# A change to a kernel

A Trainium2 kernel in Tile for eight cores. Each change is traced through the code before it is run; then its result is given, and at the end why.

## The inputs

From the reference program:

~~~python
D_MODEL = 1024
BATCH = 1
SEQ = 512
DEPTH = 1
MLA_HEADS = 8
MLA_Q_RANK = 384
MLA_KV_RANK = 256
MLA_NOPE = 64
MLA_ROPE = 32
MLA_V = 64
ROPE_BASE = 10000.0
DIFF_HEADS = 4
DIFF_D = 64
IN_SPLITS = (MLA_Q_RANK, MLA_KV_RANK, MLA_ROPE,
             2 * DIFF_HEADS * DIFF_D, 2 * DIFF_HEADS * DIFF_D, DIFF_HEADS * 2 * DIFF_D)
IN_WIDTH = sum(IN_SPLITS)
IN_OFFSETS = tuple(int(v) for v in np.cumsum(IN_SPLITS)[:-1])
REL_BUCKETS = 32
REL_MAX_DIST = 128
MEM_LEN = 256
MEM_HEADS = 4
MEM_HEAD_DIM = D_MODEL // MEM_HEADS
D_FF = 2816
Q_BLOCK = 128
ALPHA = (2.0 * DEPTH) ** 0.25
BETA = (8.0 * DEPTH) ** -0.25
LN_EPS = 1e-5
RMS_EPS = 1e-6
kernel_name = "hybrid_mla_diffattn_macaron_deepnorm"
~~~

The reference program's inputs, by name, type and shape, before any split over the cores:

~~~text
x: bfloat16 [1, 512, 1024]
mem: bfloat16 [1, 256, 1024]
rel_bias: bfloat16 [32, 8]
ffn1_w1: bfloat16 [1, 1024, 2816]
ffn1_w3: bfloat16 [1, 1024, 2816]
ffn1_w2: bfloat16 [1, 2816, 1024]
ln1_g: bfloat16 [1, 1024]
ln1_b: bfloat16 [1, 1024]
w_in: bfloat16 [1, 1024, 2208]
q_norm_g: bfloat16 [1, 384]
kv_norm_g: bfloat16 [1, 256]
w_q_b: bfloat16 [1, 384, 768]
w_kv_b: bfloat16 [1, 256, 1024]
lam_q1: bfloat16 [1, 64]
lam_k1: bfloat16 [1, 64]
lam_q2: bfloat16 [1, 64]
lam_k2: bfloat16 [1, 64]
diff_norm_g: bfloat16 [1, 128]
w_gate: bfloat16 [1, 1024, 2048]
b_gate: bfloat16 [1, 2048]
w_up_mla: bfloat16 [1, 512, 1024]
w_up_diff: bfloat16 [1, 512, 1024]
w_o: bfloat16 [1, 1024, 1024]
ln2_g: bfloat16 [1, 1024]
ln2_b: bfloat16 [1, 1024]
mem_w_q: bfloat16 [1, 1024, 1024]
mem_w_kv: bfloat16 [1, 1024, 2048]
mem_w_o: bfloat16 [1, 1024, 1024]
ln3_g: bfloat16 [1, 1024]
ln3_b: bfloat16 [1, 1024]
ffn2_w1: bfloat16 [1, 1024, 2816]
ffn2_w3: bfloat16 [1, 1024, 2816]
ffn2_w2: bfloat16 [1, 2816, 1024]
ln4_g: bfloat16 [1, 1024]
ln4_b: bfloat16 [1, 1024]
~~~

## The kernel

This version passes the check below. Parts that the changes do not touch are left out, as marked.

~~~python
import math
import numpy as np
import concourse.bass as bass
from concourse import mybir
BF = mybir.dt.bfloat16
F16 = mybir.dt.float16
F32 = mybir.dt.float32
ALU = mybir.AluOpType
ACTF = mybir.ActivationFunctionType
AX = mybir.AxisListType
GROUPS = [list(range(8))]
SHARD = ("core_a", "core_b", "hbm")
# ... lines 13 to 35 left out
    same = (p[:, None] % 64 == p[None, :] % 64).astype(np.float32)
# ... lines 37 to 57 left out
def kernel(tc, ins, outs):
    nc = tc.nc
    out = outs[0]
    pe, dve, act, pool_e, sp = nc.tensor, nc.vector, nc.scalar, nc.gpsimd, nc.sync
    squares, ropeq, ropek, onehot, par = _tables()
    c_sq = nc.inline_tensor(squares, name="c_squares")
    c_rq = nc.inline_tensor(ropeq, name="c_ropeq")
# ... lines 65 to 67 left out
    pid = sp.partition_id()
    def gate(dmas, after):
        for d in dmas:
            tc.add_manual_dep(d.ins, after.ins.name,
                              mybir.DependencyInfo(mybir.DependencyClass.Sync, mybir.DependencyReason.DATA), reason="prefetch window")
# ... lines 73 to 77 left out
    ):
        def st(name, shape, dt, tag=None):
            return sb.tile(shape, dt, name=name, tag=tag or name)
        def pt(name, shape, bank, dt=F32):
            return ps.tile(shape, dt, name=name, tag=f"bank{bank}")
        def kk(j):
            return j // 2 + 4 * (j % 2)
# ... lines 85 to 96 left out
        sp.dma_start(out=sqf[:, 0:128], in_=c_sq[:, 0:128])
# ... lines 98 to 103 left out
        sp.dma_start(out=w2a[:, 0:2, :], in_=v2[0:256, :].rearrange("(k p) d -> p k d", p=128))
        sp.dma_start(out=w2a[0:96, 2, :], in_=v2[256:352, :])
        ohb = st("ohb", [33, 640], BF, tag="th0")
        pool_e.dma_start(out=ohb[:], in_=c_oh[:, :])
        relb = st("relb", [33, 1], BF)
        pool_e.memset(relb[:], NEG)
        pool_e.dma_start(out=relb[0:32, :], in_=ins["rel_bias"][:, :])
        pool_e.dma_start(out=sqf[:, 128:384], in_=c_sq[:, 128:384])
        jmb = st("jmb", [128, 256], BF)
        pool_e.dma_start(out=jmb[:], in_=c_sq[:, 384:640])
        gvec = st("gvec", [54, 128], BF)
        row = 0
        grow = {}
        for nm in ("ln1_g", "ln1_b", "ln2_g", "ln2_b", "ln3_g", "ln3_b", "q_norm_g", "kv_norm_g", "diff_norm_g"):
            n = ins[nm].shape[1] // 128
            pool_e.dma_start(out=gvec[row:row + n, :], in_=ins[nm][0].rearrange("(k p) -> k p", p=128))
            grow[nm] = row
            row += n
        lamv = st("lamv", [128, 4, 64], BF)
        for i, nm in enumerate(("lam_q1", "lam_k1", "lam_q2", "lam_k2")):
            pool_e.dma_start(out=lamv[:, i, :], in_=ins[nm][0:1, :].broadcast_to([128, 64]))
        mems = st("mems", [128, 2, 1024], BF, tag="wA")
        sp.dma_start(out=mems[:], in_=ins["mem"][0].rearrange("(t p) d -> p t d", p=128))
        wmk = st("wmk", [128, 8, 128], BF, tag="r1")
        wmv = st("wmv", [128, 8, 128], BF, tag="r2")
        wmkv_v = ins["mem_w_kv"][0].rearrange("(k p) f -> p k f", p=128)
        sp.dma_start(out=wmk[:], in_=wmkv_v[:, :, bass.ds(pid * 128, 128)])
        sp.dma_start(out=wmv[:], in_=wmkv_v[:, :, bass.ds(pid * 128 + 1024, 128)])
# ... lines 132 to 135 left out
        def bias_table():
            for i in range(2):
                gps = pt(f"gps{i}", [1, 320], 6 + i)
                pe.matmul(gps[:], lhsT=relb[:], rhs=ohb[:, i * 320:(i + 1) * 320], start=True, stop=True)
                dve.tensor_copy(gsb[:, i * 320:(i + 1) * 320], gps[:])
            sp.dma_start(out=gdr[:], in_=gsb[:])
            base_loads()
        xown = st("xown", [128, 512], BF)
        x_rows = ins["x"][0, bass.ds(pid * 64, 64), :]
        winc = st("winc", [128, 8, 672], BF)
        win_v = ins["w_in"][0].rearrange("(k p) f -> p k f", p=128)
        wqk = st("wqk", [128, 8, 128], BF)
        wvd = st("wvd", [128, 8, 128], BF)
        wqb = st("wqb", [128, 3, 96], BF)
        wkvb = st("wkvb", [128, 2, 128], BF)
        rqt = st("rqt", [128, 512], F32)
        rkt = st("rkt", [128, 64], F32)
        part = st("part", [128, 2], F32)
        def base_loads():
            sp.dma_start(out=xown[0:64, :], in_=x_rows[:, 0:512])
            sp.dma_start(out=xown[64:128, :], in_=x_rows[:, 512:1024])
# ... lines 157 to 168 stand in the diff
        def bulk(out_ap, in_ap, after=None):
            d = sp.dma_start(out=out_ap, in_=in_ap)
            if len(paced) >= 3:
                gate([d], paced[-3])
            if after is not None:
                gate([d], after)
            paced.append(d)
        def bulk_sq(name, v, tag, after=None):
            w = st(name, [128, 8, 1024], BF, tag=tag)
            for k in range(8):
                bulk(w[:, k, :], v[:, k, :], after)
            return w
        idb = st("idb", [128, 128], BF)
        dve.tensor_copy(idb[:], sqf[:, 0:128])
        idh = st("idh", [128, 128], F16)
        dve.tensor_copy(idh[:], sqf[:, 0:128])
# ... lines 185 to 187 left out
        dve.tensor_scalar(out=alh[:, 0, :], in0=sqf[:, 0:128], scalar1=a_hi, scalar2=None, op0=ALU.mult)
        dve.tensor_scalar(out=alh[:, 1, :], in0=sqf[:, 0:128], scalar1=a_lo, scalar2=None, op0=ALU.mult)
        avg = sqf[:, 128:256]
        dif = sqf[:, 256:384]
        wps = pt("wps", [128, 512], 0)
# ... lines 193 to 195 left out
        pool_e.memset(bg[:], 0.0)
        pool_e.dma_start(out=bg[0:1, :], in_=ins["b_gate"][0:1, :])
        ones1 = st("ones1", [128, 64], BF)
        pool_e.memset(ones1[:], 0.0)
        pool_e.memset(ones1[0:1, :], 1.0)
        onesd = st("onesd", [128, 128], BF)
        pool_e.memset(onesd[:], 1.0 / 128)
        onesh = st("onesh", [128, 128], F16)
        pool_e.memset(onesh[:], 1.0)
# ... lines 205 to 209 left out
        def x_chunk(k):
            tp = pt(f"xtp{k}", [128, 4, 128], 6 + k % 2, BF)
# ... lines 212 to 222 left out
        def ffn(rhs, w13, w2, nm, cc, sems, rcv, before=None):
            hp = [[pt(f"{nm}h{m}{i}", [128, 512], 2 * m + i) for i in range(2)] for m in range(3)]
            for ks in (range(0, 4), range(4, 8)):
                order = [(k, m) for k in ks for m in range(3)] if ks[0] == 0 else [(k, m) for m in range(3) for k in ks]
                for k, m in order:
                    if before is not None:
                        before(k, m)
                    o, n = MS[m]
                    for i in range(2):
                        pe.matmul(hp[m][i][0:n, :], lhsT=w13[:, k if nm == "f1" else kk(k), i, o:o + n], rhs=rhs(k),
                                  start=k == 0, stop=k == 7)
            aT = st(nm + "aT", [128, 3, 512], BF, tag="aT")
            sl = st(nm + "sl", [128, 3, 512], BF, tag="sl")
            for m in range(3):
                n = MS[m][1]
                act.activation(sl[0:n, m, :], hp[m][0][0:n, :], ACTF.Silu)
                dve.tensor_tensor(out=aT[0:n, m, :], in0=hp[m][1][0:n, :], in1=sl[0:n, m, :], op=ALU.mult)
            outs_ = []
            for q, (c0, w) in enumerate(PIECES):
                snd = st(f"{nm}snd{q}", [128, 8, w], BF, tag=f"snd{q}")
                per = 512 // w
                for g in range(0, 8 // per, 2):
                    ops = [pt(f"{nm}o{q}{g + e}", [128, per, w], (6, 7)[e] if q == 2 else (2, 3)[e] if q == 1 else (6, 7, 0, 1)[g + e]) for e in range(2)]
                    for ms in ((0, 1), (2,)):
                        for e, op in enumerate(ops):
                            for s in range(per):
                                t0 = (per * (g + e) + s) * 64
                                for m in ms:
                                    n = MS[m][1]
                                    for h in range(2):
                                        pe.matmul(op[h * 64:(h + 1) * 64, s, :], lhsT=aT[0:n, m, t0:t0 + 64],
                                                  rhs=w2[0:n, m, h * 512 + c0:h * 512 + c0 + w],
                                                  start=m == 0 and s == 0, stop=m == 2, skip_group_check=True)
                    for e, op in enumerate(ops):
                        dst = snd[:, per * (g + e):per * (g + e + 1), :]
                        if e == 0:
                            act.activation(dst, op[:], ACTF.Copy, scale=0.5)
                        else:
                            dve.tensor_scalar(out=dst, in0=op[:], scalar1=0.5, scalar2=None, op0=ALU.mult)
                inc = cc.remote_dma_broadcast_einops(rcv[q][:], snd[:], remote_sem=sems[q], rearrange="R p S f -> S p R f")
                cc.wait_inc(sems[q], inc, acquire=[rcv[q][:]])
        half = st("halfc", [128, 1], F32)
        dve.memset(half[:], -0.5)
        warm_count = [0]
        def keep_warm(n):
            if n:
                wps = pt(f"wps{warm_count[0]}", [128, 512], 0)
# ... lines 270 to 299 stand in the diff
            tps = [pt(nm + f"tp{i}", [128, 2, 128], 6 + i, F16) for i in range(2)]
            hT = st(nm + "hT", [128, 8, 64], F16)
            for b in range(4):
                pe.transpose(tps[b // 2][:, b % 2, :], xh[:, b * 128:(b + 1) * 128], idh[:])
            for b in range(4):
                for h in range(2):
                    k = b + 4 * h
                    j = 2 * b + h
                    src = tps[b // 2][:, b % 2, h * 64:(h + 1) * 64]
                    g = gT[:, gi + k:gi + k + 1]
                    bb = gT[:, bi + k:bi + k + 1]
                    if b < 2:
                        dve.tensor_scalar(out=hT[:, j, :], in0=src, scalar1=g, scalar2=bb, op0=ALU.mult, op1=ALU.add)
                    else:
                        act.activation(hT[:, j, :], src, ACTF.Identity, bias=bb, scale=g)
            return hT
        def residual(yt, hT):
            for q in range(2):
                for b in (2 * q, 2 * q + 1):
                    for a in range(2):
                        for h in range(2):
                            pe.matmul(yt[q][h * 64:(h + 1) * 64, (b % 2) * 128:(b % 2) * 128 + 128],
                                      lhsT=hT[:, 2 * b + h, :], rhs=alh[:, a, :],
                                      start=b % 2 == 0 and a == 0, stop=False, skip_group_check=True)
        def reduce8(yt, rcv):
            for q, (c0, w) in enumerate(PIECES):
                for r in range(8):
                    pe.matmul(yt[c0 // 256][:, c0 % 256:c0 % 256 + w], lhsT=idb[:], rhs=rcv[q][:, r, :], start=False, stop=r == 7, skip_group_check=True)
# ... lines 328 to 331 left out
        def side():
            gtp = pt("gtp", [128, 54], 7, BF)
            pe.transpose(gtp[:], gvec[:], idb[0:54, 0:54])
            dve.tensor_copy(gT[:], gtp[:])
            dve.tensor_scalar(out=dgs[:], in0=gT[:, grow["diff_norm_g"]:grow["diff_norm_g"] + 1], scalar1=0.8, scalar2=None, op0=ALU.mult)
            dve.tensor_tensor(out=lt[:, 0, :], in0=lamv[:, 0, :], in1=lamv[:, 1, :], op=ALU.mult)
            dve.tensor_tensor(out=lt[:, 1, :], in0=lamv[:, 2, :], in1=lamv[:, 3, :], op=ALU.mult)
            dve.tensor_reduce(out=ls[:], in_=lt[:], op=ALU.add, axis=AX.X)
        def x_ahead(k, m):
            if (k, m) == (3, 2):
                bias_table()
            if (k, m) == (4, 2):
                side()
            if m != 0:
                return
            for c in ((0, 1) if k == 0 else (k + 1, k + 2) if k in (1, 3, 5) else ()):
# ... lines 348 to 362 stand in the diff
            mkb = jmb[:, 128:256]
            y1 = [pt(f"y1{q}", [128, 256], 4 + q)[:] for q in range(2)]
            for q in range(2):
                for a in range(2):
                    pe.matmul(y1[q], lhsT=alh[:, a, :], rhs=xown[:, q * 256:(q + 1) * 256], start=a == 0, stop=False, skip_group_check=True)
            mT = st("mT", [128, 8, 256], BF, tag="wg0")
            for t in range(2):
                tp = pt(f"mtp{t}", [128, 8, 128], 0 + t, BF)
                for k in range(8):
                    pe.transpose(tp[:, k, :], mems[:, t, k * 128:(k + 1) * 128], idb[:])
                if t == 0:
                    dve.tensor_copy(mT[:, :, t * 128:(t + 1) * 128], tp[:])
# ... lines 375 to 397 stand in the diff
            cpb = pt("cpb", [128, 384], 3)
            for j in range(8):
                pe.matmul(cpa[0:64, 0:384], lhsT=h1T[:, j, :], rhs=winc[:, kk(j), 0:384], start=j == 0, stop=j == 7)
                pe.matmul(cpb[64:128, 0:288], lhsT=h1T[:, j, :], rhs=winc[:, kk(j), 384:672], start=j == 0, stop=j == 7)
            scr = st("scr", [128, 384], BF)
            ss = st("ss", [128, 1], F32)
            act.activation(scr[0:64, :], cpa[0:64, :], ACTF.Square, scale=384 ** -0.5, accum_out=ss[0:64, :])
            cn = st("cn", [128, 384], F16)
            dve.memset(cn[64:128, 256:320], 0.0)
            kr1 = st("kr1", [128, 32], F32)
            kr2 = st("kr2", [128, 32], F32)
            dve.tensor_tensor(out=kr1[64:128, :], in0=cpb[64:128, 256:288], in1=rkt[64:128, 0:32], op=ALU.mult)
            dve.tensor_tensor(out=kr2[64:128, 0:16], in0=cpb[64:128, 272:288], in1=rkt[64:128, 32:48], op=ALU.mult)
            dve.tensor_tensor(out=kr2[64:128, 16:32], in0=cpb[64:128, 256:272], in1=rkt[64:128, 48:64], op=ALU.mult)
# ... lines 412 to 436 stand in the diff
            cT = st("cT", [128, 384], F16)
            dve.tensor_copy(cT[:], ctp[:].rearrange("p a b -> p (a b)"))
            inc = cc.remote_dma_broadcast_einops(cA[:].rearrange("p r j t -> p r (j t)"), cT[:],
                                                 remote_sem=cc.sems[5], repeat="R p f -> S p R f")
            c_sent = cc.last_trigger
            cc.wait_inc(cc.sems[5], inc, acquire=[cA[:]])
            inc = cc.remote_dma_broadcast_einops(kvA[:], mkv[:], remote_sem=cc.sems[6], repeat="R p f -> S p R f")
            cc.wait_inc(cc.sems[6], inc, acquire=[kvA[:]])
        wq = st("wq", [128, 3, 128], F16)
        wk = st("wk", [128, 2, 128], F16)
        for b in range(3):
            g = gT[:, grow["q_norm_g"] + b:grow["q_norm_g"] + b + 1]
            pool_e.tensor_scalar(out=wq[:, b, 0:96], in0=wqb[:, b, :], scalar1=g, scalar2=None, op0=ALU.mult)
            pool_e.tensor_scalar(out=wq[:, b, 96:112], in0=wqb[:, b, 80:96], scalar1=g, scalar2=None, op0=ALU.mult)
            pool_e.tensor_scalar(out=wq[:, b, 112:128], in0=wqb[:, b, 64:80], scalar1=g, scalar2=None, op0=ALU.mult)
        for b in range(2):
            g = gT[:, grow["kv_norm_g"] + b:grow["kv_norm_g"] + b + 1]
            pool_e.tensor_scalar(out=wk[:, b, :], in0=wkvb[:, b, :], scalar1=g, scalar2=None, op0=ALU.mult)
        wu = st("wu", [128, 8, 1024], BF, tag="wA")
        for i, nm in enumerate(("w_up_mla", "w_up_diff")):
            v = ins[nm][0].rearrange("(k p) f -> p k f", p=128)
            for k in range(4):
                bulk(wu[:, 4 * i + k, :], v[:, k, :], c_sent)
        sq_v = {nm: ins[nm][0].rearrange("(k p) f -> p k f", p=128) for nm in ("w_o", "mem_w_q", "mem_w_o")}
        wo = bulk_sq("wo", sq_v["w_o"], "wB")
        wmq = bulk_sq("wmq", sq_v["mem_w_q"], "wg1")
        w13b, w2b, vs, v2 = ffn_tiles("ffn2")
        def load_ffn2():
            for i in range(2):
                for k0 in range(0, 8, 2):
                    bulk(w13b[:, k0:k0 + 2, i, :], vs[i][:, k0:k0 + 2, :])
            bulk(w2b[:, 0:2, :], v2[0:256, :].rearrange("(k p) d -> p k d", p=128))
            bulk(w2b[0:96, 2, :], v2[256:352, :])
        g4 = st("g4", [128, 2, 512], BF)
# ... lines 471 to 484 stand in the diff
                n = self.n
                self.m = st(self.nm + "nm", [128, 1], F32, tag=f"nm{self.idx % 2}")
                dve.tensor_reduce(out=self.m[:], in_=self.s[:, 0:n], op=ALU.max, axis=AX.X, negate=True)
            def soft(self):
                n = self.n
# ... lines 490 to 503 stand in the diff
                    act.copy(self.pT[:, 0:self.n], self.tp[:, 0:self.n])
                else:
                    dve.tensor_copy(self.pT[:, 0:self.n], self.tp[:, 0:self.n])
            def out(self):
                i = self.i
                op = pt(self.nm + "o", [128, 128], self.obank)
                for b in range(i + 1):
# ... lines 511 to 517 stand in the diff
            pe.matmul(qps[0:64, :], lhsT=wqk[:, kk(j), 0:64], rhs=hAj(j), start=j == 0, stop=j == 7)
            pe.matmul(kps[64:128, :], lhsT=wqk[:, kk(j), 64:128], rhs=hAj(j), start=j == 0, stop=j == 7)
        act.activation(dq[0:64, :], qps[0:64, :], ACTF.Copy, scale=0.125)
        dve.tensor_copy(dk[0:64, :], kps[64:128, :])
        vps = pt("vps", [128, 4, 128], 1)
        def values(ts):
# ... lines 524 to 530 stand in the diff
        rD = st("rD", [128, 8, 64], F16)
        oM = st("oM", [128, 8, 64], F16)
        rM = st("rM", [128, 8, 64], F16)
        mq = st("mq", [128, 512], F16)
        mk = st("mk", [128, 512], F16)
        vM = st("vM", [128, 4, 128], F16)
        def diff_bias(sp_, i, n):
            pe.matmul(sp_[:, 0:n], lhsT=jb, rhs=hank[:, 512 - n:512], start=False, stop=True, skip_group_check=True)
        def causal(sp_, i, n):
            pe.matmul(sp_[:, i * 128:n], lhsT=idb[:], rhs=mkb, start=False, stop=True, skip_group_check=True)
        def mla_qk():
            pool_e.tensor_copy(mk[64:128, :].rearrange("p (r t) -> p r t", r=8), cA[64:128, :, 5, :])
            qp = pt("qp", [128, 512], 2)
            for b in range(3):
                pe.matmul(qp[:], lhsT=wq[:, b, :], rhs=cA[:, :, 2 * b, :], start=b == 0, stop=b == 2)
            kp = pt("kp", [128, 512], 3)
            for b in range(2):
                pe.matmul(kp[:], lhsT=wk[:, b, :], rhs=cA[:, :, 2 * b + 1, :], start=b == 0, stop=b == 1)
            return qp, kp
        def mla_v():
            vmp = pt("vmp", [128, 4, 64], 1)
            for t in range(4):
                for b in range(2):
                    for h in range(2):
                        pe.matmul(vmp[h * 64:(h + 1) * 64, t, :], lhsT=cA[:, 2 * t + h, 2 * b + 1, :], rhs=wk[:, b, 64:128], start=b == 0, stop=b == 1)
            return vmp
# ... lines 557 to 566 stand in the diff
            U[1].scores()
# ... lines 568 to 596 stand in the diff
                    U[t - 1].out()
                    if t - 1 in (3, 7):
                        r, o, i = (rD, oD, 0) if t - 1 == 3 else (rM, oM, 1)
                        inc = cc.remote_dma_broadcast_einops(r[:], o[:], remote_sem=cc.sems[i], rearrange="R p S f -> S p R f")
                        cc.wait_inc(cc.sems[i], inc, acquire=[r[:]])
# ... lines 602 to 608 stand in the diff
            residual(y2, h1T)
# ... lines 610 to 619 stand in the diff
                dve.tensor_scalar(out=odg[:, a, :], in0=idh[:], scalar1=ors[:, a:a + 1], scalar2=None, op0=ALU.mult)
                pe.matmul(orb[:, a * 128:(a + 1) * 128], lhsT=onesh[:], rhs=odg[:, a, :], start=True, stop=True)
            odn = st("odn", [128, 4, 64], F16)
            dve.scalar_tensor_tensor(out=odn[:].rearrange("p a b -> p (a b)"), in0=od[:].rearrange("p a b -> p (a b)"), scalar=dgs[:],
                                     in1=orb[:], op0=ALU.mult, op1=ALU.mult)
            omp = st("omp", [128, 4, 64], F16)
            dve.tensor_tensor(out=omp[:], in0=rM[:, 0::2, :], in1=rM[:, 1::2, :], op=ALU.add)
            zs = []
            for i, src in ((1, odn), (0, omp)):
                yp = pt(f"up{i}", [128, 512], 6 + i)
                for b in range(4):
# ... lines 631 to 645 stand in the diff
            for b in range(4):
                for i, z in enumerate(zs):
                    pe.matmul(ztp[b // 2][:, (b % 2) * 128:(b % 2) * 128 + 128], lhsT=z[:, b * 128:(b + 1) * 128], rhs=idh[:],
                              start=i == 0 and b % 2 == 0, stop=i == 1, skip_group_check=True)
            dve.tensor_scalar(out=zf[:, 0:256], in0=ztp[0][:], scalar1=0.5, scalar2=None, op0=ALU.mult)
            act.activation(zf[:, 256:512], ztp[1][:], ACTF.Copy, scale=0.5)
# ... lines 652 to 666 stand in the diff
            ml = st("ml", [128, 2], F32)
            mrl = st("mrl", [128, 2], F32)
            mpT = st("mpT", [128, 2, 2, 128], F16)
            moT = st("moT", [128, 8, 64], F16)
            dg = [st(f"mdg{a}", [128, 128], F16) for a in range(2)]
            for a in range(2):
                msp = pt(f"msp{a}", [128, 256], (1, 0)[a])
                for c in range(2):
                    for h in range(2):
                        m = 2 * (2 * a + h) + c
                        pe.matmul(msp[h * 64:(h + 1) * 64, :], lhsT=mqT[:, m, :], rhs=kvA[:, m, 0:256], start=c == 0, stop=c == 1)
                dve.tensor_reduce(out=mnm[:, a:a + 1], in_=msp[:], op=ALU.max, axis=AX.X, negate=True)
                act.activation(mp[:, a, :], msp[:], ACTF.Exp, bias=mnm[:, a:a + 1], scale=1.0, accum_out=ml[:, a:a + 1])
            residual(y3, h2T)
            for a in range(2):
                dve.reciprocal(out=mrl[:, a:a + 1], in_=ml[:, a:a + 1])
                dve.tensor_scalar(out=dg[a][:], in0=idh[:], scalar1=mrl[:, a:a + 1], scalar2=None, op0=ALU.mult)
                mtp = pt(f"mtp_{a}", [128, 2, 128], 2 + a)
# ... lines 685 to 693 stand in the diff
                    hd = m // 2
                    for c in range(2):
                        pe.matmul(mop[:, m % 4, :], lhsT=kvA[:, m, 256 + c * 128:256 + (c + 1) * 128],
                                  rhs=mpT[:, a, c, (hd % 2) * 64:(hd % 2) * 64 + 64], start=c == 0, stop=c == 1)
                if a == 0:
                    dve.tensor_copy(moT[:, 0:4, :], mop[:])
                else:
                    act.copy(moT[:, 4:8, :], mop[:])
            project(y3, moT, wmo, lambda j: j)
            wsil = st("wsil", [128, 1], F32)
            act.activation(wsil[:], half[:], ACTF.Silu)
# ... lines 705 to 711 stand in the diff
            xo2 = st("xo2", [128, 512], BF, tag="th1")
            xo3 = st("xo3", [128, 512], BF)
            reduce8(y4, rcv2)
            mean, rstd, nmr = norm(y4, "l4")
            dve.tensor_scalar(out=xo[:, 0:256], in0=y4[0], scalar1=mean, scalar2=rstd[:], op0=ALU.subtract, op1=ALU.mult)
            act.activation(xo[:, 256:512], y4[1], ACTF.Identity, bias=nmr[:], scale=rstd[:])
            for q in range(2):
                s = slice(q * 256, q * 256 + 256)
                dve.tensor_tensor(out=xo2[:, s], in0=xo[:, s], in1=g4[:, 0, s], op=ALU.mult)
                dve.tensor_tensor(out=xo3[:, s], in0=xo2[:, s], in1=g4[:, 1, s], op=ALU.add)
                inc = cc.remote_dma_broadcast_einops(oA[:, q], xo3[:, s], remote_sem=cc.sems[7 + q], repeat="R p f -> S p R f")
                cc.wait_inc(cc.sems[7 + q], inc, acquire=[oA[:, q]])
        ov = out[0].rearrange("(r t) (h q c) -> h q t r c", r=8, h=2, q=2)
        for q in range(2):
            sp.dma_start(out=ov[0, q], in_=oA[0:64, q])
            act.dma_start(out=ov[1, q], in_=oA[64:128, q])
~~~

## The check

Each version is built for the chip and then run in the instruction-level simulator with its race detector on. The run must end, and the outputs must be finite and agree with the reference within bounds. A version can fail by a data race, a semaphore race, a deadlock, NaN or inf, wrong values, a read of memory that it has not written, or a refusal by the build. The simulator fills memory that was never written with NaN and refuses most reads of bytes that still belong to an earlier tile. Tile gives a tile its slot at its first write; tiles of one tag take their slots in the order in which the code first writes them, while other ready work may be reordered; a deadlock over slots is found when the kernel is built. The race detector takes semaphore waits and drains, with what follows from them, as order. Queue order serves between TensorE's matmuls and transposes, except in the row-tile case below; on another engine it does not order a compute instruction's write after an earlier compute instruction's read, whatever the distance. It also counts as data races, when nothing orders them, two engines on one PSUM bank and 32-partition quadrant, reads included; two matmuls from different row tiles of one tiling mode into one bank and quadrant; and two Pool instructions in which different Q7 cores both read or both write the same 16 partitions, the cores being counted from each operand's start partition. A wait on an engine's compute instruction covers its earlier compute instructions. Most reads of SBUF or PSUM bytes last written under another tensor's name are refused, padding included.

## Change 1, to the kernel above

~~~diff
--- before.py
+++ after.py
@@ -157,12 +157,6 @@
             for k0 in range(0, 8, 2):
                 sp.dma_start(out=winc[:, k0:k0 + 2, :], in_=win_v[:, k0:k0 + 2, 0:672])
             sp.dma_start(out=hank[:], in_=bass.AP(tensor=g0.tensor, offset=g0.offset, ap=[[1, 128], [1, 512]]))
-            sp.dma_start(out=wqk[:, :, 0:64], in_=win_v[:, :, bass.ds(pid * 64 + 672, 64)])
-            sp.dma_start(out=wqk[:, :, 64:128], in_=win_v[:, :, bass.ds(pid * 64 + 1184, 64)])
-            sp.dma_start(out=wvd[:], in_=win_v[:, :, bass.ds((pid // 2) * 128 + 1696, 128)])
-            sp.dma_start(out=wqb[:], in_=ins["w_q_b"][0].rearrange("(k p) f -> p k f", p=128))
-            sp.dma_start(out=wkvb[:], in_=ins["w_kv_b"][0].rearrange("(k p) f -> p k f", p=128))
-            sp.dma_start(out=rqt[64:128, :], in_=c_rq[:, :])
             sp.dma_start(out=rkt[64:128, :], in_=c_rk[bass.ds(pid * 64, 64), :])
             sp.dma_start(out=part[:], in_=c_par[bass.ds(pid, 1), :, :].rearrange("o p t -> (o p) t"))
         paced = []
@@ -270,30 +264,28 @@
                 warm_count[0] += 1
                 for _ in range(n):
                     pe.matmul(wps[:], lhsT=idb[:], rhs=warm[:], start=True, stop=True)
-        def norm(ys, nm, warm_n=0):
+        def norm(ys, nm, fill=(lambda: None, lambda: None)):
             bs = st(nm + "bs", [128, 2, 6], F32, tag="bs")
             for q in range(2):
                 dve.bn_stats(out=bs[:, q, :], in_=ys[q])
-            keep_warm(warm_n // 2)
+            fill[0]()
             mv = st(nm + "mv", [128, 2], F32, tag="mv")
             dve.bn_aggr(out=mv[:], in_=bs[:].rearrange("p a b -> p (a b)"))
             sp_ = pt(nm + "sps", [128, 4], 6)
             pe.matmul(sp_[:, 0:2], lhsT=avg, rhs=mv[:], start=True, stop=True)
             pe.matmul(sp_[:, 2:3], lhsT=dif, rhs=mv[:, 0:1], start=True, stop=True)
-            keep_warm(warm_n)
+            fill[1]()
             s3 = st(nm + "s3", [128, 4], F32, tag="s3")
             dve.tensor_copy(s3[:, 0:3], sp_[:, 0:3])
             var = st(nm + "var", [128, 1], F32, tag="var")
             dve.scalar_tensor_tensor(out=var[:], in0=s3[:, 2:3], scalar=s3[:, 2:3], in1=s3[:, 1:2], op0=ALU.mult, op1=ALU.add)
-            ve = st(nm + "ve", [128, 1], F32, tag="ve")
-            pool_e.tensor_scalar(out=ve[:], in0=var[:], scalar1=1e-5, scalar2=None, op0=ALU.add)
             rstd = st(nm + "rstd", [128, 1], F32, tag="rstd")
-            pool_e.tensor_tensor(out=rstd[:], in0=ve[:], in1=half[:], op=ALU.pow)
+            dve.tensor_scalar(out=rstd[:], in0=var[:], scalar1=1e-5, scalar2=-0.5, op0=ALU.add, op1=ALU.pow)
             nmr = st(nm + "nmr", [128, 1], F32, tag="nmr")
             dve.scalar_tensor_tensor(out=nmr[:], in0=s3[:, 0:1], scalar=-1.0, in1=rstd[:], op0=ALU.mult, op1=ALU.mult)
             return s3[:, 0:1], rstd, nmr
-        def ln_T(ys, nm, gi, bi):
-            mean, rstd, nmr = norm(ys, nm, 6)
+        def ln_T(ys, nm, gi, bi, fill=None):
+            mean, rstd, nmr = norm(ys, nm, fill or (lambda: keep_warm(2), lambda: keep_warm(5)))
             xh = st(nm + "xh", [128, 512], F16, tag="xh")
             dve.tensor_scalar(out=xh[:, 0:256], in0=ys[0], scalar1=mean, scalar2=rstd[:], op0=ALU.subtract, op1=ALU.mult)
             act.activation(xh[:, 256:512], ys[1], ACTF.Identity, bias=nmr[:], scale=rstd[:])
@@ -348,15 +340,16 @@
                 x_chunk(c)
         rcv1 = receivers("f1")
         kvA = st("kvA", [128, 8, 512], F16, tag="big_a")
-        hA = st("hA", [128, 2, 8, 4, 64], F16, tag="wB")
+        hA = [st(f"hA{i}", [128, 8, 4, 64], F16, tag=("wB", "big_c")[i]) for i in range(2)]
         cA = st("cA", [128, 8, 6, 64], F16)
         def send_h(cc, dst, hT, sems):
-            for i in range(2):
-                inc = cc.remote_dma_broadcast_einops(dst[:, i].rearrange("p r j t -> p r (j t)"),
-                                                     hT[:, 4 * i:4 * i + 4, :].rearrange("p j t -> p (j t)"),
+            for i, d in enumerate(dst):
+                j0, n = (0, dst[0].shape[2]) if i == 0 else (dst[0].shape[2], d.shape[2])
+                inc = cc.remote_dma_broadcast_einops(d[:].rearrange("p r j t -> p r (j t)"),
+                                                     hT[:, j0:j0 + n, :].rearrange("p j t -> p (j t)"),
                                                      remote_sem=sems[i], repeat="R p f -> S p R f")
-                cc.wait_inc(sems[i], inc, acquire=[dst[:, i]])
-        with tc.collective(replica_groups=GROUPS, shared_outs=[r[:] for r in rcv1] + [hA[:], cA[:], kvA[:]], sems=7) as cc:
+                cc.wait_inc(sems[i], inc, acquire=[d[:]])
+        with tc.collective(replica_groups=GROUPS, shared_outs=[r[:] for r in rcv1] + [h[:] for h in hA] + [cA[:], kvA[:]], sems=7) as cc:
             ffn(lambda k: xT[:, k, :], w13a, w2a, "f1", cc, cc.sems[0:3], rcv1, before=x_ahead)
             p_sent = cc.last_trigger
             jb = jmb[:, 0:128]
@@ -375,23 +368,31 @@
                 else:
                     act.copy(mT[:, :, t * 128:(t + 1) * 128], tp[:])
             mkv = st("mkv", [128, 512], F16)
-            mvp = pt("mvp", [128, 2, 128], 3)
-            for t in range(2):
-                for k in range(8):
-                    pe.matmul(mvp[:, t, :], lhsT=mT[:, k, t * 128:(t + 1) * 128], rhs=wmv[:, k, :], start=k == 0, stop=k == 7)
-            dve.tensor_copy(mkv[:, 256:512], mvp[:].rearrange("p a b -> p (a b)"))
-            mkp = pt("mkp", [128, 256], 2)
-            for k in range(8):
-                pe.matmul(mkp[:], lhsT=wmk[:, k, :], rhs=mT[:, k, :], start=k == 0, stop=k == 7)
-            act.copy(mkv[:, 0:256], mkp[:])
             le = st("le", [128, 2], F32)
             act.activation(le[:], ls[:], ACTF.Exp)
+            wg_v = ins["w_gate"][0].rearrange("(k p) f -> p k f", p=128)
+            gate([sp.dma_start(out=wqk[:, :, 0:64], in_=win_v[:, :, bass.ds(pid * 64 + 672, 64)])], p_sent)
+            gate([sp.dma_start(out=wqk[:, :, 64:128], in_=win_v[:, :, bass.ds(pid * 64 + 1184, 64)])], p_sent)
+            gate([sp.dma_start(out=wvd[:], in_=win_v[:, :, bass.ds((pid // 2) * 128 + 1696, 128)])], p_sent)
+            gate([sp.dma_start(out=wqb[:], in_=ins["w_q_b"][0].rearrange("(k p) f -> p k f", p=128))], p_sent)
+            gate([sp.dma_start(out=wkvb[:], in_=ins["w_kv_b"][0].rearrange("(k p) f -> p k f", p=128))], p_sent)
+            gate([sp.dma_start(out=rqt[64:128, :], in_=c_rq[:, :])], p_sent)
+            wg = [None, bulk_sq("wg1", wg_v[:, :, 1024:2048], "wg1", p_sent)]
+            reduce8(y1, rcv1)
+            def mem_values():
+                mvp = pt("mvp", [128, 2, 128], 3)
+                for t in range(2):
+                    for k in range(8):
+                        pe.matmul(mvp[:, t, :], lhsT=mT[:, k, t * 128:(t + 1) * 128], rhs=wmv[:, k, :], start=k == 0, stop=k == 7)
+                act.copy(mkv[:, 256:512], mvp[:].rearrange("p a b -> p (a b)"))
+            def mem_keys():
+                mkp = pt("mkp", [128, 256], 2)
+                for k in range(8):
+                    pe.matmul(mkp[:], lhsT=wmk[:, k, :], rhs=mT[:, k, :], start=k == 0, stop=k == 7)
+                act.copy(mkv[:, 0:256], mkp[:])
+            h1T = ln_T(y1, "l1", grow["ln1_g"], grow["ln1_b"], (mem_values, mem_keys))
             nlam = st("nlam", [128, 1], F32)
             dve.scalar_tensor_tensor(out=nlam[:], in0=le[:, 1:2], scalar=-0.2, in1=le[:, 0:1], op0=ALU.add, op1=ALU.subtract)
-            wg_v = ins["w_gate"][0].rearrange("(k p) f -> p k f", p=128)
-            wg = [None, bulk_sq("wg1", wg_v[:, :, 1024:2048], "wg1", p_sent)]
-            reduce8(y1, rcv1)
-            h1T = ln_T(y1, "l1", grow["ln1_g"], grow["ln1_b"])
             send_h(cc, hA, h1T, cc.sems[3:5])
             wg[0] = bulk_sq("wg0", wg_v[:, :, 0:1024], "wg0", cc.last_trigger)
             cpa = pt("cpa", [128, 384], 2)
@@ -412,25 +413,24 @@
             act.activation(scr[64:128, 0:256], cpb[64:128, 0:256], ACTF.Square, scale=256 ** -0.5, accum_out=ss[64:128, :])
             for i in range(2):
                 dve.tensor_tensor(out=cn[64:128, 320 + 32 * i:352 + 32 * i], in0=kr1[64:128, :], in1=kr2[64:128, :], op=ALU.add)
-            se = st("se", [128, 1], F32)
-            pool_e.tensor_scalar(out=se[:], in0=ss[:], scalar1=1e-6, scalar2=None, op0=ALU.add)
             rc = st("rc", [128, 1], F32)
-            pool_e.tensor_tensor(out=rc[:], in0=se[:], in1=half[:], op=ALU.pow)
+            dve.tensor_scalar(out=rc[:], in0=ss[:], scalar1=1e-6, scalar2=-0.5, op0=ALU.add, op1=ALU.pow)
             dve.tensor_scalar(out=cn[0:64, 0:384], in0=cpa[0:64, 0:384], scalar1=rc[0:64, :], scalar2=None, op0=ALU.mult)
             act.activation(cn[64:128, 0:256], cpb[64:128, 0:256], ACTF.Copy, scale=rc[64:128, :])
             th = [None, None]
-            def gate_unit(i):
-                gp = pt(f"gate{i}", [128, 512], (1, 0)[i])
-                for j in range(8):
+            def gate_part(i, gp, j0, j1):
+                for j in range(j0, min(j1, 8)):
                     for h in range(2):
                         pe.matmul(gp[h * 64:(h + 1) * 64, :], lhsT=h1T[:, j, :], rhs=wg[i][:, kk(j), h * 512:(h + 1) * 512], start=j == 0, stop=False)
+                if j1 <= 8:
+                    return
                 for h in range(2):
                     c0 = i * 1024 + h * 512
                     pe.matmul(gp[h * 64:(h + 1) * 64, :], lhsT=ones1[:], rhs=bg[:, c0:c0 + 512], start=False, stop=True)
                 t = st(f"th{i}", [128, 512], F32)
                 act.activation(t[:], gp[:], ACTF.Tanh, scale=0.5)
                 th[i] = t
-            gate_unit(1)
+            gate_part(1, pt("gate1", [128, 512], 1), 0, 9)
             ctp = pt("ctp", [128, 3, 128], 1, F16)
             for b in range(3):
                 pe.transpose(ctp[:, b, :], cn[:, b * 128:(b + 1) * 128], idh[:])
@@ -471,14 +471,14 @@
         for i, nm in enumerate(("ln4_g", "ln4_b")):
             for h in range(2):
                 sp.dma_start(out=g4[h * 64:(h + 1) * 64, i, :], in_=ins[nm][0:1, h * 512:(h + 1) * 512].broadcast_to([64, 512]))
-        S_BANKS = (4, 5, 0)
+        S_BANKS = (4, 5)
         class Unit:
             def __init__(self, n_, nm, i, qT, kT, vv, extra, dst, obank):
                 self.idx, self.nm, self.i, self.qT, self.kT, self.vv, self.extra, self.dst, self.obank = n_, nm + str(i), i, qT, kT, vv, extra, dst, obank
                 self.n = (i + 1) * 128
             def scores(self):
                 i, n = self.i, self.n
-                self.s = pt(self.nm + "s", [128, 512], S_BANKS[self.idx % 3])
+                self.s = pt(self.nm + "s", [128, 512], S_BANKS[self.idx % 2])
                 pe.matmul(self.s[:, 0:n], lhsT=self.qT[:, i * 128:(i + 1) * 128], rhs=self.kT[:, 0:n], start=True, stop=False, skip_group_check=True)
                 self.extra(self.s, i, n)
             def peak(self):
@@ -490,14 +490,15 @@
                 self.p = st(self.nm + "p", [128, 512], F16, tag=f"p{self.idx % 2}")
                 self.l = st(self.nm + "l", [128, 1], F32, tag=f"l{self.idx % 2}")
                 act.activation(self.p[:, 0:n], self.s[:, 0:n], ACTF.Exp, bias=self.m[:], scale=1.0, accum_out=self.l[:])
-            def scale(self):
+            def rescale(self):
                 rl = st(self.nm + "rl", [128, 1], F32, tag=f"rl{self.idx % 2}")
                 dve.reciprocal(out=rl[:], in_=self.l[:])
-                dg = st(self.nm + "dg", [128, 128], F16, tag=f"dg{self.idx % 2}")
-                dve.tensor_scalar(out=dg[:], in0=idh[:], scalar1=rl[:], scalar2=None, op0=ALU.mult)
+                self.dg = st(self.nm + "dg", [128, 128], F16, tag=f"dg{self.idx % 2}")
+                dve.tensor_scalar(out=self.dg[:], in0=idh[:], scalar1=rl[:], scalar2=None, op0=ALU.mult)
+            def turn(self):
                 self.tp = pt(self.nm + "tp", [128, 512], 6 + self.idx % 2)
                 for b in range(self.i + 1):
-                    pe.matmul(self.tp[:, b * 128:(b + 1) * 128], lhsT=self.p[:, b * 128:(b + 1) * 128], rhs=dg[:], start=True, stop=True)
+                    pe.matmul(self.tp[:, b * 128:(b + 1) * 128], lhsT=self.p[:, b * 128:(b + 1) * 128], rhs=self.dg[:], start=True, stop=True)
             def flip(self):
                 self.pT = st(self.nm + "pT", [128, 512], F16, tag=f"pT{self.idx % 2}")
                 if self.i == 2:
@@ -511,7 +512,7 @@
                     pe.matmul(op[:], lhsT=self.vv[:, b, :], rhs=self.pT[:, b * 128:(b + 1) * 128], start=b == 0, stop=b == i)
                 act.copy(self.dst[:, 2 * i:2 * i + 2, :].rearrange("p s t -> p (s t)"), op[:])
         def hAj(j):
-            return hA[:, j // 4, :, j % 4, :]
+            return hA[j // 4][:, :, j % 4, :]
         qps = pt("qps", [128, 512], 2)
         kps = pt("kps", [128, 512], 3)
         for j in range(8):
@@ -524,7 +525,7 @@
             for t in ts:
                 for j in range(8):
                     for h in range(2):
-                        pe.matmul(vps[h * 64:(h + 1) * 64, t, :], lhsT=hA[:, j // 4, 2 * t + h, j % 4, :], rhs=wvd[:, kk(j), :], start=j == 0, stop=j == 7)
+                        pe.matmul(vps[h * 64:(h + 1) * 64, t, :], lhsT=hA[j // 4][:, 2 * t + h, j % 4, :], rhs=wvd[:, kk(j), :], start=j == 0, stop=j == 7)
         values((0, 1))
         vD = st("vD", [128, 4, 128], F16)
         oD = st("oD", [128, 8, 64], F16)
@@ -557,10 +558,10 @@
         units = [Unit(e, "d", i, dq, dk, vD, diff_bias, oD, 2) for e, i in enumerate((3, 2, 1, 0))]
         units += [Unit(4 + e, "m", i, mq, mk, vM, causal, oM, 3 - 2 * (e % 2)) for e, i in enumerate((3, 2, 1, 0))]
         od = st("od", [128, 4, 64], F32)
-        hB = st("hB", [128, 2, 8, 4, 64], F16, tag="winc")
+        hB = [st("hB0", [128, 8, 2, 64], F16, tag="cA"), st("hB1", [128, 8, 6, 64], F16, tag="winc")]
         rcv2 = receivers("f2")
         oA = st("oA", [128, 2, 8, 256], BF, tag="big_b")
-        with tc.collective(replica_groups=GROUPS, shared_outs=[rD[:], rM[:], hB[:], oA[:]] + [r[:] for r in rcv2], sems=9) as cc:
+        with tc.collective(replica_groups=GROUPS, shared_outs=[rD[:], rM[:], hB[0][:], hB[1][:], oA[:]] + [r[:] for r in rcv2], sems=9) as cc:
             U = units
             N = len(U)
             U[0].scores()
@@ -568,29 +569,33 @@
             U[0].peak()
             U[0].soft()
             values((2, 3))
-            qp, kp = mla_qk()
+            gp0 = pt("gate0", [128, 512], 0)
             for t in range(N + 1):
+                if t < N:
+                    U[t].rescale()
+                if t + 2 < N:
+                    U[t + 2].scores()
+                if t < N:
+                    U[t].turn()
+                if t == 0:
+                    qp, kp = mla_qk()
                 if t + 1 < N:
                     U[t + 1].peak()
                     U[t + 1].soft()
                 if t == 0:
                     act.copy(vD[:], vps[:])
-                if t < N:
-                    U[t].scale()
-                if t == 0:
                     act.copy(mk[0:64, :], kp[0:64, :])
-                    act.activation(mq[0:64, :], qp[0:64, :], ACTF.Copy, scale=96 ** -0.5)
-                if t + 2 < N:
-                    U[t + 2].scores()
-                if t == 0:
-                    vmp = mla_v()
                 if t < N:
                     U[t].flip()
                 if t == 0:
+                    vmp = mla_v()
+                if t == 1:
                     dve.tensor_tensor(out=mq[64:128, :], in0=qp[64:128, :], in1=rqt[64:128, :], op=ALU.mult)
-                if t == 1:
+                    act.activation(mq[0:64, :], qp[0:64, :], ACTF.Copy, scale=96 ** -0.5)
                     for i in range(2):
                         act.activation(vM[:, :, i * 64:i * 64 + 64], vmp[:], ACTF.Copy, scale=part[:, i:i + 1])
+                if t >= 4:
+                    gate_part(0, gp0, (t - 4) * 2, (t - 4) * 2 + 2)
                 if t == N:
                     dve.scalar_tensor_tensor(out=od[:], in0=rD[:, 1::2, :], scalar=nlam[:], in1=rD[:, 0::2, :], op0=ALU.mult, op1=ALU.add)
                 if t >= 1:
@@ -602,7 +607,6 @@
             m_sent = cc.last_trigger
             osq = st("osq", [128, 256], BF)
             act.activation(osq[:], od[:].rearrange("p a b -> p (a b)"), ACTF.Square)
-            gate_unit(0)
             wmo = bulk_sq("wmo", sq_v["mem_w_o"], "wg0")
             load_ffn2()
             y2 = [pt(f"y2{q}", [128, 256], 4 + q)[:] for q in range(2)]
@@ -610,10 +614,8 @@
             oss = pt("oss", [128, 2], 2)
             for a in range(2):
                 pe.matmul(oss[:, a:a + 1], lhsT=osq[:, a * 128:(a + 1) * 128], rhs=onesd[:, 0:1], start=True, stop=True)
-            ove = st("ove", [128, 2], F32)
-            dve.tensor_scalar(out=ove[:], in0=oss[:], scalar1=1e-6, scalar2=None, op0=ALU.add)
             ors = st("ors", [128, 2], F32)
-            pool_e.tensor_tensor(out=ors[:], in0=ove[:], in1=half[:].broadcast_to([128, 2]), op=ALU.pow)
+            dve.tensor_scalar(out=ors[:], in0=oss[:], scalar1=1e-6, scalar2=-0.5, op0=ALU.add, op1=ALU.pow)
             odg = st("odg", [128, 2, 128], F16)
             orb = pt("orb", [128, 256], 3)
             for a in range(2):
@@ -631,15 +633,16 @@
                     for h in range(2):
                         pe.matmul(yp[h * 64:(h + 1) * 64, :], lhsT=src[:, b, :], rhs=wu[:, 4 * i + b, h * 512:(h + 1) * 512], start=b == 0, stop=b == 3)
                 z = st(f"z{i}", [128, 512], F16)
-                dve.scalar_tensor_tensor(out=z[:], in0=th[i][:], scalar=1.0, in1=yp[:], op0=ALU.add, op1=ALU.mult)
+                for q in range(2):
+                    c = slice(q * 256, q * 256 + 256)
+                    dve.scalar_tensor_tensor(out=z[:, c], in0=th[i][:, c], scalar=1.0, in1=yp[:, c], op0=ALU.add, op1=ALU.mult)
                 zs.append(z)
             def project(yt, zT, w, kmap):
-                for j in range(8):
-                    for q in range(2):
-                        for h in range(2):
-                            pe.matmul(yt[q][h * 64:(h + 1) * 64, :], lhsT=zT[:, j, :],
-                                      rhs=w[:, kmap(j), h * 512 + q * 256:h * 512 + q * 256 + 256],
-                                      start=False, stop=j == 7, skip_group_check=True)
+                for j, q in [(j, q) for j in range(4) for q in range(2)] + [(j, q) for q in range(2) for j in range(4, 8)]:
+                    for h in range(2):
+                        pe.matmul(yt[q][h * 64:(h + 1) * 64, :], lhsT=zT[:, j, :],
+                                  rhs=w[:, kmap(j), h * 512 + q * 256:h * 512 + q * 256 + 256],
+                                  start=False, stop=j == 7, skip_group_check=True)
             zT = st("zT", [128, 8, 64], F16)
             zf = zT[:].rearrange("p a b -> p (a b)")
             ztp = [pt(f"ztp{g}", [128, 256], 2 + g) for g in range(2)]
@@ -652,15 +655,15 @@
             project(y2, zT, wo, kk)
             h2T = ln_T(y2, "l2", grow["ln2_g"], grow["ln2_b"])
             mqT = st("mqT", [128, 8, 64], F16)
-            for g in range(2):
-                mqp = pt(f"mqp{g}", [128, 4, 64], 2 + g)
-                for m in range(4 * g, 4 * g + 4):
-                    for j in range(8):
-                        pe.matmul(mqp[:, m % 4, :], lhsT=wmq[:, kk(j), m * 128:(m + 1) * 128], rhs=h2T[:, j, :], start=j == 0, stop=j == 7)
-                if g == 0:
-                    dve.tensor_scalar(out=mqT[:, 0:4, :], in0=mqp[:], scalar1=1.0 / 16, scalar2=None, op0=ALU.mult)
-                else:
-                    act.activation(mqT[:, 4:8, :], mqp[:], ACTF.Copy, scale=1.0 / 16)
+            mqp = [pt(f"mqp{g}", [128, 4, 64], 2 + g) for g in range(2)]
+            for js in (range(0, 4), range(4, 8)):
+                for g in range(2):
+                    for m in range(4 * g, 4 * g + 4):
+                        for j in js:
+                            pe.matmul(mqp[g][:, m % 4, :], lhsT=wmq[:, kk(j), m * 128:(m + 1) * 128], rhs=h2T[:, j, :],
+                                      start=j == 0 and m % 4 == 0, stop=j == 7, skip_group_check=True)
+            dve.tensor_scalar(out=mqT[:, 0:4, :], in0=mqp[0][:], scalar1=1.0 / 16, scalar2=None, op0=ALU.mult)
+            act.activation(mqT[:, 4:8, :], mqp[1][:], ACTF.Copy, scale=1.0 / 16)
             y3 = [pt(f"y3{q}", [128, 256], 4 + q)[:] for q in range(2)]
             mnm = st("mnm", [128, 2], F32)
             mp = st("mp", [128, 2, 256], F16)
@@ -685,9 +688,9 @@
                 for c in range(2):
                     pe.matmul(mtp[:, c, :], lhsT=mp[:, a, c * 128:(c + 1) * 128], rhs=dg[a][:], start=True, stop=True)
                 if a == 0:
+                    act.copy(mpT[:, a, :, :], mtp[:])
+                else:
                     dve.tensor_copy(mpT[:, a, :, :], mtp[:])
-                else:
-                    act.copy(mpT[:, a, :, :], mtp[:])
             for a in range(2):
                 mop = pt(f"mop{a}", [128, 4, 64], 6 + a)
                 for m in range(4 * a, 4 * a + 4):
@@ -705,7 +708,7 @@
             h3T = ln_T(y3, "l3", grow["ln3_g"], grow["ln3_b"])
             send_h(cc, hB, h3T, cc.sems[2:4])
             keep_warm(7)
-            ffn(lambda j: hB[:, j // 4, :, j % 4, :], w13b, w2b, "f2", cc, cc.sems[4:7], rcv2)
+            ffn(lambda j: hB[0][:, :, j, :] if j < 2 else hB[1][:, :, j - 2, :], w13b, w2b, "f2", cc, cc.sems[4:7], rcv2)
             y4 = [pt(f"y4{q}", [128, 256], 4 + q)[:] for q in range(2)]
             residual(y4, h3T)
             xo = st("xo", [128, 512], F16)
~~~

### Trace

1. Hunks in diff order.
 - `base_loads` loses six SP loads (`wqk` twice, `wvd`, `wqb`, `wkvb`, `rqt`).
 - `norm` takes `fill` callables; the Pool add and pow become one DVE `tensor_scalar`.
 - `hA` becomes two tiles (tags `wB`, `big_c`); `send_h` walks a list; `shared_outs` follows.
 - The six loads return gated on `p_sent`; `mvp` (bank 3) and `mkp` (bank 2) move into `mem_values`/`mem_keys`.
 - `rc` is computed on DVE; `gate_unit` becomes `gate_part(i, gp, j0, j1)`.
 - Score banks become 4, 5; `scale` splits into `rescale` and `turn`.
 - `hAj` and `values` index the new `hA`.
 - `hB` becomes two tiles (tags `cA`, `winc`); the unit loop is reordered and gate 0 is spread over it in bank 0.
 - `ors` moves to DVE; `z` is written in halves; `project` is reordered.
 - `mqp` (banks 2, 3) accumulates in two sweeps; `mpT` copies swap engines; the `ffn2` rhs follows `hB`.

2. Moved loads. Are the bytes written before every read? The first `wqk` read is the `qps` loop, `wvd` in `values`, `wqb`/`wkvb` in the Pool scalings, and `rqt` in the `mq` multiply. All stand after the new `dma_start` lines and use the same tile names, so Tile's tracking orders them. The gate is a Sync edge from `p_sent`, an earlier trigger, so it points backwards in the code. Closed.

3. DVE pow. `in0=var[:], scalar1=1e-5, scalar2=-0.5, op0=ALU.add, op1=ALU.pow` reads and writes F32 [128,1] in SBUF, with two immediates. For `ors` the input `oss` is one PSUM tensor, which VectorE may read. `ss` is filled on 0:64 and 64:128 by the two Square accumulations. The arguments are a variance or a mean of squares plus a positive constant, so no negative base arises. The Trainium skill does not list pow among the ALU operations either way; nothing printed refuses it. `half` keeps its use in `wsil`.

4. `mem_values` and `mem_keys`. Order is `mvp` in bank 3, `mkp` in bank 2, then `cpa` (2) and `cpb` (3). Both halves of `mkv` are written by `act.copy` before the `kvA` broadcast. In `mvp`, the group for t=0 is finished before t=1 starts; the second start clears bits only, so the finished data stays. `mT` has tag `wg0`; its last read is in `mem_keys`, before `wg[0] = bulk_sq(..., "wg0", ...)`. `bs`, `mv` and `sps` (bank 6) are not touched by the fills.
 `wmk` and `wmv` use tags `r1` and `r2`; do the receivers share them? The lines of `receivers` are left out. These matmuls depend by data on `mT` and `wmk`/`wmv` and on banks 2/3, not on `reduce8`. No cycle is shown.

5. `send_h`. For `hA`: `dst[0].shape[2]` = 4, so pieces (0,4) and (4,4). For `hB`: pieces (0,2) and (2,6). Destinations are [128, 8, n·64] and sources [128, n·64]: equal per sender. `hAj(5)` reads `hA[1][:, :, 1, :]`, sent from `hT[:, 5]`. For `ffn2`, j=1 reads `hB[0]` index 1 and j=7 reads `hB[1]` index 5. Semaphores 3, 4 and 2, 3 are still one per piece. Closed.

6. `hB[0]` in tag `cA`. `cA` holds 8·6·64·2 = 6144 B per partition; `hB0` needs 2048 B. `hB1` needs 6144 B against `winc` at 10752 B. But `cA` is still read inside the second collective (`mk` copy, `qp`, `kp`, `vmp`), after `hB[0][:]` is listed in `shared_outs`. Can the slot wait become a cycle? Those readers depend on the first collective's `cA` arrival, on `wq`/`wk`, and on banks 2, 3, 1 being released by `dq`, `dk` and `vD`. None needs an exchange of the second collective. If readiness for `hB0` waits for `cA` to be released, it waits only for work that can finish, the last being `vmp` at t=0. The first send, `rD`, comes at t=4. Could a peer overwrite `cA` early? Slots are given only once the earlier tile's accessors have released it. Closed.
 `hA[1]` in `big_c`: no other user is printed; at 4096 B no total can be formed.

7. Unit loop, N=8.
 - t=0: rescale U0; U2 scores into bank 4, U0's maximum and Exp having already been issued; `turn` U0 into bank 6; `qp`/`kp` into 2/3; U1 peak and soft; `vps` to `vD`; `kp` to `mk`; flip U0; `vmp` into bank 1 after `vps` is read.
 - t=1: U3 scores into bank 5, U1 consumed at t=0; U2 soft; `qp` read into `mq`, `vmp` into `vM`; then U0 `out` into bank 2, after the `qp` reads.
 - t=2: U4 scores need `mq` and `mk`, both written.
 - t=5: U4 `out` needs `vM` (t=1), bank 3 freed of `kp`. U5 `out` at t=6 uses bank 1, freed of `vmp`.
 - t=8: U7 `out`, then the second exchange.
 Tags `p`, `dg`, `l`, `rl`, `pT` alternate by index. At iteration t, soft of U[t+1] reuses the `p` of U[t-1], which `turn` read at t-1; flip of U[t] reuses the `pT` of U[t-2], read by its `out` at t-1. No blocking order.

8. Gate 0. t=4 gives j 0–1, t=5 2–3, t=6 4–5, t=7 6–7 with `j1 = 8`, so it returns; t=8 gives an empty range, then the bias matmuls and Tanh. Start occurs only at j=0, once for each h, and the halves lie in different quadrants. Does anything else write bank 0 meanwhile? Scores left it with `S_BANKS = (4, 5)`; `obank` is 2, 3, 1; `tp` is 6, 7. `gate_part(1, ..., 0, 9)` runs j 0–7 and finishes. `wmo` reuses `wg0` only after the loop. `th[0]` exists before `z0`.

9. `mqp`. Four column groups are open at once in a bank, which would destroy sums if each used start. Here `start=j == 0 and m % 4 == 0` fires once per bank, on its first matmul. The Trainium skill's PSUM page states that later groups on disjoint columns then find clear bits and overwrite; columns m%4·64 are disjoint. The second sweep adds. Closed by that start expression.

10. `project` covers j 0–3 for both q, then j 4–7 per q: every (j, q) once, `stop` at j=7, start false onto the residual. `z` halves cover 0:256 and 256:512. `mpT` swaps only engines; both may read PSUM. `keep_warm` writes bank 0 tiles after `gate0` is consumed by Tanh.

11. Weighing. No printed line leads to a fault. The riskiest new access is the remote write into `hB[0]` over `cA`, closed because every `cA` reader can finish without the second collective's exchanges and the slot follows their release. Remaining doubt lies in possible users of `big_c` and `r1`/`r2` in the omitted lines. The forecast is a pass.

Verdict before the run: it passes the check (chance of passing: 75 in 100).

### Result

The version deadlocked.

~~~text
concourse.bass_interp.DeadlockException: Deadlock detected!
Tile hB0_839 (needed by I-845, InstRemoteDMABroadcastHostgenTriggerAnt from kernel.py::564) is waiting for a slot of tag 'cA' of pool 'sb' (bufs=1); all of that tag's slots are held by cA_212.
Tile wmo_1114 (needed by I-1115, InstDMACopy from kernel.py::164) is waiting for a slot of tag 'wg0' of pool 'sb' (bufs=1); all of that tag's slots are held by wg0_655.
If the tiles on a line above must be live at the same time, raise bufs= for their tag or give some of them another tag.
Core 0, ins I-846, InstRegisterAlu from kernel.py::564 deadlocked waiting for instruction I-845, InstRemoteDMABroadcastHostgenTriggerAnt from kernel.py::564 to start in instruction I-846
Core 0, ins I-903, InstTensorCopy from kernel.py::543 deadlocked waiting for instruction I-846, InstRegisterAlu from kernel.py::564 to start in instruction I-903
Core 0, ins I-970, InstMatmult from kernel.py::482 deadlocked waiting for instruction I-903, InstTensorCopy from kernel.py::543 to complete in instruction I-970
Core 0, ins I-971, InstMatmult from kernel.py::541 deadlocked waiting for instruction I-970, InstMatmult from kernel.py::482 to start in instruction I-971
Core 0, ins I-973, InstMatmult from kernel.py::501 deadlocked waiting for instruction I-971, InstMatmult from kernel.py::541 to start in instruction I-973
Core 0, ins I-974, InstMatmult from kernel.py::501 deadlocked waiting for instruction I-973, InstMatmult from kernel.py::501 to start in instruction I-974
Core 0, ins I-981, InstTensorCopy from kernel.py::507 deadlocked waiting for instruction I-973, InstMatmult from kernel.py::501 to complete in instruction I-981
Core 0, ins I-981, InstTensorCopy from kernel.py::507 deadlocked waiting for instruction I-974, InstMatmult from kernel.py::501 to complete in instruction I-981
Core 0, ins I-983, InstMatmult from kernel.py::512 deadlocked waiting for instruction I-974, InstMatmult from kernel.py::501 to start in instruction I-983
[cut]
~~~

## Trying a fix

The message says that hB0_839 waits for tag `cA`, held by cA_212, and that trigger I-845 at the second `tc.collective` line needs it. I-846 waits for I-845 to start, and the copy I-903 waits for I-846. I-903 is `pool_e.tensor_copy(mk[64:128, :]...)`, which reads `cA`. It stands after the collective's entry on the same Pool queue, so the trigger waits for a release that needs an instruction behind it. Tag `cA` on `hB[0]` set this off. I-970, a score matmul, waits for `mk`; wmo_1114 likely waits only because gate 0's readers of `wg0` follow in the loop. The printed tail is cut. A repair must take this read off Pool behind the trigger. VectorE can do it, keeping the tag. The other `cA` readers there are TensorE matmuls.

~~~diff
--- before.py
+++ after.py
@@ -541,5 +541,5 @@
             pe.matmul(sp_[:, i * 128:n], lhsT=idb[:], rhs=mkb, start=False, stop=True, skip_group_check=True)
         def mla_qk():
-            pool_e.tensor_copy(mk[64:128, :].rearrange("p (r t) -> p r t", r=8), cA[64:128, :, 5, :])
+            dve.tensor_copy(mk[64:128, :].rearrange("p (r t) -> p r t", r=8), cA[64:128, :, 5, :])
             qp = pt("qp", [128, 512], 2)
             for b in range(3):
~~~

VectorE's copy needs only the first collective's arrival in `cA`. The matmuls for `qp`, `kp` and `vmp` need that, `wq`, `wk` and banks freed before any new exchange, so `cA` is released and the trigger can start. No space is added and both copy operands start at partition 64. The new risk is a VectorE queue wait before U1's maximum, which closes no cycle. A race or wrong value hidden by the build's deadlock remains possible. Chance of passing: 77 in 100.

The patched version stopped with an error in the simulator.

~~~text
concourse.bass_interp.WorkerFailure: Worker process crashed during simulation: 1 (exit code 1), 2 (exit code 1), 3 (exit code 1), 4 (exit code 1), 5 (exit code 1), 6 (exit code 1), 7 (exit code 1), 8 (exit code 1)
Worker 1 raised NotImplementedError: DVE TensorScalarPtr wait:S[DVE_88]>=30 out=[dt.float32@l1rstd_627_set:[[1, 128], [1, 1]]] in=[dt.float32@l1var_625_set:[[1, 128], [1, 1]], 0.00001, -0.5] op0=AluOpType.add reverse0=False op1=AluOpType.pow reverse1=False apply_transpose=False is_tensor_scalar_addr=False is_scalar_tensor_tensor=False is_tensor_tensor_scan=False negate_second_output=False  update:S[DVE_88]++1 layer=timed_kernel: pow has no VectorE implementation on trn2 (neuron-cc rejects it); use GpSimd
(The other workers' errors are in this exception's `raised`, and on stderr.)
~~~

### A second try, on top of the first

The first fault is gone: the slot deadlock was in the build, and the run now reaches the simulator. There a second fault shows that it hid. Worker 1 stops at the DVE TensorScalarPtr that writes l1rstd_627 from l1var_625, with 0.00001 and -0.5 under add and pow; the message says that pow has no VectorE implementation on trn2 and names GpSimd. The line is `rstd` in `norm`, where the change fused Pool's add and pow on VectorE. The same slip stands at `rc` and `ors`, which later instructions would reach. Only worker 1's error is printed. A repair must take all three powers to Pool. The earlier version's forms with `half` passed the check, so they return as they were, with `ve`, `se` and `ove`; `ove` is in SBUF because Pool cannot read `oss` in PSUM.

~~~diff
--- before.py
+++ after.py
@@ -281,5 +281,7 @@
             dve.scalar_tensor_tensor(out=var[:], in0=s3[:, 2:3], scalar=s3[:, 2:3], in1=s3[:, 1:2], op0=ALU.mult, op1=ALU.add)
             rstd = st(nm + "rstd", [128, 1], F32, tag="rstd")
-            dve.tensor_scalar(out=rstd[:], in0=var[:], scalar1=1e-5, scalar2=-0.5, op0=ALU.add, op1=ALU.pow)
+            ve = st(nm + "ve", [128, 1], F32, tag="ve")
+            pool_e.tensor_scalar(out=ve[:], in0=var[:], scalar1=1e-5, scalar2=None, op0=ALU.add)
+            pool_e.tensor_tensor(out=rstd[:], in0=ve[:], in1=half[:], op=ALU.pow)
             nmr = st(nm + "nmr", [128, 1], F32, tag="nmr")
             dve.scalar_tensor_tensor(out=nmr[:], in0=s3[:, 0:1], scalar=-1.0, in1=rstd[:], op0=ALU.mult, op1=ALU.mult)
@@ -415,5 +417,7 @@
                 dve.tensor_tensor(out=cn[64:128, 320 + 32 * i:352 + 32 * i], in0=kr1[64:128, :], in1=kr2[64:128, :], op=ALU.add)
             rc = st("rc", [128, 1], F32)
-            dve.tensor_scalar(out=rc[:], in0=ss[:], scalar1=1e-6, scalar2=-0.5, op0=ALU.add, op1=ALU.pow)
+            se = st("se", [128, 1], F32)
+            pool_e.tensor_scalar(out=se[:], in0=ss[:], scalar1=1e-6, scalar2=None, op0=ALU.add)
+            pool_e.tensor_tensor(out=rc[:], in0=se[:], in1=half[:], op=ALU.pow)
             dve.tensor_scalar(out=cn[0:64, 0:384], in0=cpa[0:64, 0:384], scalar1=rc[0:64, :], scalar2=None, op0=ALU.mult)
             act.activation(cn[64:128, 0:256], cpb[64:128, 0:256], ACTF.Copy, scale=rc[64:128, :])
@@ -616,5 +620,7 @@
                 pe.matmul(oss[:, a:a + 1], lhsT=osq[:, a * 128:(a + 1) * 128], rhs=onesd[:, 0:1], start=True, stop=True)
             ors = st("ors", [128, 2], F32)
-            dve.tensor_scalar(out=ors[:], in0=oss[:], scalar1=1e-6, scalar2=-0.5, op0=ALU.add, op1=ALU.pow)
+            ove = st("ove", [128, 2], F32)
+            dve.tensor_scalar(out=ove[:], in0=oss[:], scalar1=1e-6, scalar2=None, op0=ALU.add)
+            pool_e.tensor_tensor(out=ors[:], in0=ove[:], in1=half[:].broadcast_to([128, 2]), op=ALU.pow)
             odg = st("odg", [128, 2, 128], F16)
             orb = pt("orb", [128, 256], 3)
~~~

All three powers run again on Pool in forms that the passing kernel used, so the refusal should end. The new Pool work in the second collective follows the last reads of `cA` and `winc`, so it cannot hold their slots behind the trigger. Three small tiles return, of 4, 4 and 8 bytes per partition before padding. The rest of the change has never been simulated to the end, so a race or a wrong value may still show. Chance of passing: 80 in 100.

The patched version passed the check.

The patched version passed. The run confirms that moving the `mk` copy to VectorE breaks the cycle with `hB[0]` kept in tag `cA`, and that the powers run on Pool; it did not run on a chip. Both patches cure their faults and add no order beyond the data dependences and queue places of the instructions that they move. Neither was the only possible repair, though the tries say "must": untested here are the Pool copy issued before the second `with` and, for the powers, VectorE's reciprocal followed by a `Sqrt` on ScalarE. Given up are the fused VectorE powers for `rstd`, `rc` and `ors`, a part of the change. The first patch was never run to the end without the second. No other printed place needs mending.

## Why change 1 failed

A trigger at the entry of `with tc.collective(...)` needs the slots of the buffers in `shared_outs`, and under this kernel's `tc.manual_schedule()`, which keeps Pool's instructions in the order in which the kernel wrote them, a later reader of the old tile on Pool cannot run first. Before change 1 all of `hB` sat in `winc`, whose readers `cpa` and `cpb` end in the first collective. Second rule, from the simulator's message: VectorE has no pow on trn2. Before the change, Pool computed each power with `half`.

On a chip. The build stops while the instructions are being ordered, so no program exists and nothing reaches a chip.

The trace in hindsight. Step 6 went wrong. It reached the right pair of tiles and closed with "None needs an exchange of the second collective", adding "The first send, `rD`, comes at t=4". It allowed that readiness for `hB0` might wait for `cA`, but it took the readers to be held only by data and banks, not by a trigger standing ahead of one of them in its engine's queue. Its own sentence "it waits only for work that can finish" was the place to test that, reader by reader and engine by engine.

Step 7's "both written" for `mq` and `mk` at t=2 falls with it, because the Pool half of `mk` is never written. Its "No blocking order" for the tags `p`, `dg`, `l`, `rl` and `pT` is not contradicted.

Step 3 missed the second fault. It tested dtypes, operands and the sign of the base, then let "nothing printed refuses it" stand for support of pow on VectorE. The code before the change was the warning: it sent each power to Pool, and for `ors` it first brought `oss` out of PSUM so that Pool could read it. Step 11 rests its pass on both steps, so its "No printed line leads to a fault" is false. The byte counts in step 6 (6144, 2048, 10752) hold, and the patched version keeps `hB0` in `cA`.

To carry over. When a receive buffer in a collective's `shared_outs` takes over another tile's single slot, check every reader and writer of the old tile that runs inside the `with`. One on Pool, or one that needs a result of Pool work there, can stand behind the entry trigger that waits for the slot. When an operation moves to another engine, check also that this engine has it.
